# Transformer layer with latent attention, retention, squared-ReLU MLP and gated side input

A Trainium2 kernel in Tile, and a series of changes to it. Each change is traced through the code, then its result is given.

The kernel holds activations transposed, with features on partitions and 512 tokens along the free dimension, and runs a Python list of steps in order through `run_steps`. Weight chunks are fetched by `prepare`, most of them into `wraw` slots, and split by `load_chunk` into a high and a low F32R part, so that `mm3` forms each product from three matmuls into PSUM. Up to the MLP, activations rotate mostly through 45 `dyn` slots and 16 `keep` slots, and some partial results are parked in DRAM tiles by `aside` and read back later. Latent attention comes first, then retention with seven-product block multiplication and a gate, then the output projection, the MLP and the side input. Tile inserts the semaphores from the accesses to each tile, while matmuls and some other instructions are also held to program order by `keep_in_program_order`.

## The inputs

The reference program's inputs, by name, type and shape:

~~~text
x: float32 [1, 512, 1024]
p: float32 [1, 1, 512, 256]
positions: int32 [1, 512]
norm_mix: float32 [1, 1024]
w_in: float32 [1, 1024, 8896]
ret_norm: float32 [1, 2048]
q_lat_norm: float32 [1, 384]
kv_lat_norm: float32 [1, 256]
w_uq: float32 [1, 384, 1536]
w_ukv: float32 [1, 256, 2048]
q_norm: float32 [1, 192]
k_norm: float32 [1, 192]
w_br: float32 [1, 2048, 1024]
w_bm: float32 [1, 1024, 1024]
w_o: float32 [1, 1024, 1024]
norm_mlp: float32 [1, 1024]
w_up: float32 [1, 1024, 4096]
w_down: float32 [1, 4096, 1024]
norm_ple: float32 [1, 1024]
w_ple_gate: float32 [1, 1024, 1024]
w_ple: float32 [1, 256, 1024]
~~~

## The kernel

This version passes the check below. Parts that the changes do not touch are left out, as marked.

~~~python
from contextlib import ExitStack
import numpy as np
import concourse.bass as bass
import concourse.tile as tile
from concourse import mybir
from concourse._compat import with_exitstack
F32 = mybir.dt.float32
F32R = mybir.dt.float32r
I32 = mybir.dt.int32
AF = mybir.ActivationFunctionType
ALU = mybir.AluOpType
AX = mybir.AxisListType
P = 128
S = 512
D = 1024
RH, RQK, RV = 4, 256, 512
MH, NOPE, ROPE, VD = 8, 128, 64, 128
QL, KVL = 384, 256
QKD = NOPE + ROPE
DFF = 4096
EPS = 1e-6
O_RQ, O_RK, O_RV, O_RG, O_CQ, O_CKV, O_KR, O_GR, O_GM = 0, 1024, 2048, 4096, 6144, 6528, 6784, 6848, 7872
G_MIX, G_RET, G_QL, G_KVL, G_QN, G_QA, G_QB, G_KN, G_KR, G_MLP, G_PLE, G_N = (
    0, 8, 24, 27, 29, 30, 31, 32, 33, 34, 42, 50)
C_ID, C_MASK, C_IND, C_INVR, C_INVM, C_SGN, C_N = 0, 128, 256, 260, 261, 262, 263
NDYN, NKEEP, NW, NRAW, NDRAW, AHEAD, PREP, EARLY, PAD = 45, 16, 3, 6, 4, 1, 3, 1, 104
GROUPS = DFF // 1024
def _tiles(w, rows, cols):
    m = w[rows][:, cols]
    nk = m.shape[0] // P
    return m.reshape(nk, P, m.shape[1]).transpose(1, 0, 2).reshape(P, nk * m.shape[1])
def _rng(a, n):
    return np.arange(a, a + n)
def chunk_specs():
    spec = {}
    def add(key, name, rows, cols):
        spec[key] = (len(rows) // P * len(cols), lambda w: _tiles(w[name], rows, cols))
# ... lines 38 to 90 left out
def constants():
# ... lines 92 to 97 left out
    c[:, C_INVM] = np.tile(10000.0 ** (-np.arange(32, dtype=np.float64) / 32), 4)
    c[64:96, C_SGN] = -1.0
    c[96:128, C_SGN] = 1.0
    log_g = np.log1p(-np.exp2(-5.0 - np.arange(RH)))
    diff = (np.arange(640) - 128)[None, :] - np.arange(P)[:, None]
    dec = np.where(diff >= 0, np.exp(np.maximum(diff, 0)[None] * log_g[:, None, None]), 0.0) * RQK ** -0.5
    return c, dec.astype(np.float32)
@with_exitstack
def trunk_layer(ctx: ExitStack, tc: tile.TileContext, xT, pT, pos, gains, const, decay, wstream, outT):
    nc = tc.nc
    cpool = ctx.enter_context(tc.tile_pool(name="cpool", bufs=1))
    small = ctx.enter_context(tc.tile_pool(name="small", bufs=3))
    small.tile([P, PAD], F32, tag="pad", name="pad", bufs=1)
    wpool = ctx.enter_context(tc.tile_pool(name="wpool", bufs=NW))
    keep = ctx.enter_context(tc.tile_pool(name="keep", bufs=NKEEP))
    spill = ctx.enter_context(tc.tile_pool(name="spill", bufs=1, space=bass.MemoryType.DRAM))
    head = ctx.enter_context(ExitStack())
    hpool = head.enter_context(tc.tile_pool(name="hpool", bufs=1))
    dyn = head.enter_context(tc.tile_pool(name="dyn", bufs=NDYN))
    psum = head.enter_context(tc.tile_pool(name="psum", bufs=8, space=bass.MemoryType.PSUM))
    tail = ctx.enter_context(ExitStack())
    hpool.tile([P, 128], F32, tag="pad", name="hpad")
    TT, STT, TS = nc.vector.tensor_tensor, nc.vector.scalar_tensor_tensor, nc.vector.tensor_scalar
    ACT = nc.scalar.activation
    def MM(*a, **k):
        return tc.keep_in_program_order(nc.tensor.matmul(*a, **k))
    def T(name, dtype=F32):
        return dyn.tile([P, S], dtype, tag="t", name=name)
    def K(name, dtype=F32):
        return keep.tile([P, S], dtype, tag="k", name=name)
    def B(name):
        return psum.tile([P, S], F32, tag="ps", name=name)
    def sm(name, m=4, keep=False):
        return small.tile([P, m], F32, tag=name if keep else f"s_{name}", name=name, bufs=1 if keep else 2)
    cst = cpool.tile([P, C_N], F32, tag="cst", name="cst")
    gn = cpool.tile([P, G_N], F32, tag="gn", name="gn")
    ones = cpool.tile([P, 32], F32, tag="ones", name="ones")
    maskr = hpool.tile([P, 3 * P], F32R, tag="maskr", name="maskr")
    identr = hpool.tile([P, P], F32R, tag="identr", name="identr")
    ath = hpool.tile([P, 1408], F32R, tag="ath", name="ath")
    atl = hpool.tile([P, 1408], F32R, tag="atl", name="atl")
    ident = cst[:, C_ID:C_ID + P]
    def g(col):
        return gn[:, col:col + 1]
    def at(j):
        o, n = ((640, 512), (256, 384), (1152, 256), (0, 256))[j]
        return ath[:, o:o + n], atl[:, o:o + n]
    spec = chunk_specs()
    offset, o = {}, 0
    for key, (width, _) in spec.items():
        offset[key] = o
        o += P * width
    steps, wt = [], {}
    def step(key, fn, *args):
        steps.append((key, fn, args))
    def chunk(key):
        width, o = spec[key][0], offset[key]
        fetched.add(key)
        return wstream[o:o + P * width].rearrange("(p c) -> p c", p=P)
    dw, fetched = {}, set()
    def prepare(key):
        if key[0] == "sw":
            _, blk, p, c = key
            def more(raw, kb, fb):
                nc.gpsimd.dma_start(raw, chunk(("w", blk, kb, fb, c)), accum_op=ALU.add)
            if p in (6, 4):
                return more(dw[blk, "t", c], *((0, 0) if p == 6 else (1, 0)))
            kb, fb = {1: (0, 0), 7: (0, 1), 2: (1, 0), 5: (0, 1), 3: (1, 1)}[p]
            nm = f"{blk[0]}{blk[1]}{p}{c}"
            if p == 7 and blk[0] == "dn":
                raw = tail_pool["w"].tile([P, 1024], F32, tag="draw", name="dr_" + nm, bufs=NDRAW)
            else:
                raw = wpool.tile([P, 1024], F32, tag="wraw", name="wr_" + nm, bufs=NRAW)
            nc.sync.dma_start(raw, chunk(("w", blk, kb, fb, c)))
            dw[blk, "t" if p == 7 else p, c] = raw
            if p == 7:
                more(raw, 1, 1)
            elif p == 5:
                more(raw, 0, 0)
            return
        width = spec[key][0]
        nm = "_".join(str(x) for x in key)
        raw = wpool.tile([P, width], F32, tag="wraw", name="wr_" + nm, padded_shape=[P, 1024], bufs=NRAW)
        nc.sync.dma_start(raw, chunk(key))
        dw[key] = raw
    def load_chunk(key):
        sign = 1.0
        if key[0] == "sw":
            _, blk, p, c = key
            raw = dw[blk, "t" if p in (7, 6, 4) else p, c]
            nm = f"{blk[0]}{blk[1]}{p}{c}"
            if p in (1, 4) and blk[0] != "dn":
                sign = -1.0
        else:
            raw = dw[key]
            nm = "_".join(str(x) for x in key)
        width = raw.shape[-1]
        hi = wpool.tile([P, width], F32R, tag="whi", name="wh_" + nm, padded_shape=[P, 1024])
        lo = wpool.tile([P, width], F32R, tag="wlo", name="wl_" + nm, padded_shape=[P, 1024])
        ACT(hi, raw, AF.Copy, scale=sign)
        if sign > 0:
            TT(lo, raw, hi.bitcast(F32), op=ALU.subtract)
        else:
            STT(lo, raw, sign, hi.bitcast(F32), op0=ALU.mult, op1=ALU.subtract)
        wt[key] = (hi, lo)
    def run_steps():
        order = list(dict.fromkeys(k for k, _, _ in steps if k is not None))
        rank = {k: i for i, k in enumerate(order)}
        loaded = prepared = len(wt)
        for key, fn, args in steps:
            if key is not None:
                while loaded < min(len(order), rank[key] + 1 + AHEAD):
                    if prepared == loaded:
                        prepare(order[prepared])
                        prepared += 1
                    load_chunk(order[loaded])
                    loaded += 1
                while prepared < min(len(order), rank[key] + 1 + PREP) and (tail_pool or order[prepared][0] == "sw"):
                    prepare(order[prepared])
                    prepared += 1
                fn(wt[key], *args)
            else:
                fn(*args)
        assert fetched == set(spec), fetched ^ set(spec)
    def mm3(ps, stat, mov, first, last, **k):
        (sh, sl), (mh, ml) = stat, mov
        MM(ps, sl, mh, start=first, stop=False, **k)
        MM(ps, sh, ml, start=False, stop=False, **k)
        MM(ps, sh, mh, start=False, stop=last, **k)
    def cut(pair, a, n=P):
        return pair[0][:, a:a + n], pair[1][:, a:a + n]
    def split(src, name, scale=None, hi=None, lo=None):
        hi = T(name + "h", F32R) if hi is None else hi
        lo = T(name + "l", F32R) if lo is None else lo
        if scale is None:
            ACT(hi, src, AF.Copy)
            TT(lo, src, hi.bitcast(F32), op=ALU.subtract)
        else:
            ACT(hi, src, AF.Copy, scale=scale)
            STT(lo, src, scale, hi.bitcast(F32), op0=ALU.mult, op1=ALU.subtract)
        return hi, lo
    def proj(ps, acts, w, base=0, stride=P, k0=0, k1=None):
        n = len(acts)
        for k in range(k0, n if k1 is None else k1):
            mm3(ps, cut(w, base + (k - k0) * stride), acts[k], k == 0, k == n - 1)
        return ps
    def rsqrt(y, a, m):
        t = sm(f"nt{m}", m)
        TS(y.bitcast(I32), a.bitcast(I32), 1, None, op0=ALU.logical_shift_right)
        TS(y.bitcast(I32), y.bitcast(I32), -1, 0x5F3759DF, op0=ALU.mult, op1=ALU.add)
        for _ in range(3):
            TT(t, y, y, op=ALU.mult)
            STT(t, t, -0.5, a, op0=ALU.mult, op1=ALU.mult)
            STT(y, t, 1.5, y, op0=ALU.add, op1=ALU.mult)
    def stats(st, sq, rows=P, mov=None, first=True, last=True):
        mov = ones[0:rows, 0:1] if mov is None else mov
        for b in range(4):
            MM(st[:, b], sq[0:rows, b * P:b * P + P], mov, start=first and b == 0, stop=last and b == 3,
               skip_group_check=True)
    def blocks(ps, c):
        return ps[:, 0:4 * c].rearrange("p (b c) -> p b c", c=c)
    def bcast(ps, col):
        for b in range(4):
            MM(ps[:, b * P:b * P + P], col(b).to_broadcast((P, P)), ident, is_transpose=True, start=b == 0,
               stop=b == 3, skip_group_check=True)
        return ps
    V = {}
    def aside(name, t):
        d = spill.tile([P, S], F32, tag=name, name=name + "d")
        nc.sync.dma_start(d, t)
        return d
    nc.scalar.dma_start(gn, gains)
    posi = dyn.tile([P, S], I32, tag="t", name="posi")
    nc.gpsimd.dma_start(cst, const)
    nc.gpsimd.dma_start(posi, pos.partition_broadcast(P))
    xs, xg = [], []
    for k in range(8):
        t = T(f"x{k}")
        nc.sync.dma_start(t, xT[:, k])
        xs.append(t)
        if k < 3:
            prepare(("a1", k))
            load_chunk(("a1", k))
            xg.append(split(t, f"xg{k}", g(G_MIX + k)))
    nc.vector.memset(ones, 1.0)
    nc.vector.memset(ath[:, 0:P].bitcast(F32), 0.0)
    nc.vector.memset(atl[:, 0:P].bitcast(F32), 0.0)
    nc.vector.memset(maskr.bitcast(F32), 0.0)
    def first_products(w, k):
        if k == 0:
            V["pA"] = [B(f"pA{n}") for n in range(3)]
        if k >= 3:
            xg.append(split(xs[k], f"xg{k}", g(G_MIX + k)))
        for n in range(3):
            mm3(V["pA"][n], cut(w, n * P), xg[k], k == 0, k == 7)
        ACT(xs[k], xs[k], AF.Square)
        if k:
            TT(xs[0], xs[0], xs[k], op=ALU.add)
    def latent_kv():
        V["ckv"] = [
            split(V["pA"][n], None, g(G_KVL + n), hi=K(f"ckv{n}h", F32R), lo=K(f"ckv{n}l", F32R)) for n in range(2)]
        sq = [T(f"sqkv{n}") for n in range(2)]
        for n in range(2):
            ACT(sq[n], V["pA"][n], AF.Square)
        sqk, kz = T("sqkr"), T("kz")
        ACT(sqk[0:ROPE], V["pA"][2][0:ROPE], AF.Square)
        ACT(kz, V["pA"][2], AF.Copy, scale=g(G_KR))
        TT(sq[0], sq[0], sq[1], op=ALU.add)
        V.update(sqkv=sq[0], sqkr=sqk, kz=kz)
    def latent_q(w, n):
        ps = proj(B(f"pcq{n}"), xg, w)
        V.setdefault("cq", []).append(
            split(ps, None, g(G_QL + n), hi=K(f"cq{n}h", F32R), lo=K(f"cq{n}l", F32R)))
        sq = T(f"sqcq{n}")
        ACT(sq, ps, AF.Square)
        if n:
            TT(V["sqcq"], V["sqcq"], sq, op=ALU.add)
        else:
            V["sqcq"] = sq
    def mean_rsqrt(name, st, n):
        a, r = sm(name + "a"), sm(name, keep=True)
        TS(a, st.rearrange("p b c -> p (b c)"), 1.0 / n, EPS, op0=ALU.mult, op1=ALU.add)
        rsqrt(r, a, 4)
        return r, a
    def x_stats():
        st = blocks(B("stx"), 1)
        stats(st, xs[0])
        V["rx"], _ = mean_rsqrt("rx", st, D)
        V["rx2"] = sm("rx2", keep=True)
        TT(V["rx2"], V["rx"], V["rx"], op=ALU.mult)
    def kv_stats():
        rx, rx2 = V["rx"], V["rx2"]
        pr = bcast(B("prx"), lambda b: rx[:, b:b + 1])
        V["rbc"] = T("rbc")
        ACT(V["rbc"], pr, AF.Copy)
# ... lines 333 to 349 left out
    def q_stats():
        st = blocks(B("stcq"), 1)
        stats(st, V["sqcq"])
        acq, rcq = sm("acq"), sm("rcq")
        TT(acq, st[:, :, 0], V["rx2"], op=ALU.mult)
        TS(acq, acq, 1.0 / QL, EPS, op0=ALU.mult, op1=ALU.add)
        rsqrt(rcq, acq, 4)
        TT(rcq, rcq, V["rx"], op=ALU.mult)
        for i in (2, 3):
            TT(V["f2"][:, :, i], rcq, rcq, op=ALU.mult)
            TS(V["f1"][:, :, i], rcq, QKD ** -0.5, None, op0=ALU.mult)
    def trig(name, posf, inv):
        ang, kf, c_, s_ = T(name + "a"), T(name + "k"), T(name + "c"), T(name + "s")
        TS(ang, posf, inv, None, op0=ALU.mult)
        TS(kf, ang, 1.0 / (2 * np.pi), 12582912.0, op0=ALU.mult, op1=ALU.add)
        TS(kf, kf, 12582912.0, None, op0=ALU.subtract)
        rest = 2 * np.pi
        for bits in (7, 7, 7, 0):
# ... lines 368 to 375 left out
    def mask_parts():
        ACT(maskr[:, P:2 * P], cst[:, C_MASK:C_MASK + P], AF.Copy)
        ACT(identr, ident, AF.Copy)
    def sincos(ang, c_, s_):
        tc.keep_in_program_order(ACT(s_, ang, AF.Sin))
        tc.keep_in_program_order(ACT(c_, ang, AF.Sin, scale=0.5))
        ACT(c_, c_, AF.Square)
        TS(c_, c_, -2.0, 1.0, op0=ALU.mult, op1=ALU.add)
        return c_, s_
    def angles():
        posf = T("posf")
        nc.vector.tensor_copy(posf, posi)
        V["posf"] = posf
        V["am"] = trig("tm", posf, cst[:, C_INVM:C_INVM + 1])
    def tables():
        V["cm"], V["sn"] = sincos(*V["am"])
    def ret_angles():
        V["ar"] = trig("tr", V["posf"], cst[:, C_INVR:C_INVR + 1])
    def ret_sincos():
        V["cr"], V["sr"] = sincos(*V["ar"])
    def rotary_key():
        prh = bcast(B("prho"), lambda b: V["rho"][:, b:b + 1])
        t1, t2, kr, kz = T("t1"), T("t2"), T("krot"), V["kz"]
        TT(t1[0:64], kz[0:64], V["cm"][0:64], op=ALU.mult)
        STT(t2[0:64], kz[64:128], cst[64:128, C_SGN:C_SGN + 1], V["sn"][64:128], op0=ALU.mult, op1=ALU.mult)
        TT(t1[0:64], t1[0:64], t2[0:64], op=ALU.add)
        TT(kr[0:64], t1[0:64], prh[0:64], op=ALU.mult)
        TT(kr[64:128], t1[0:64], prh[0:64], op=ALU.mult)
        V["kp"] = split(kr, "kp")
    H = [dict() for _ in range(MH)]
    zm, mo = [None] * 8, [None] * MH
    def kq_head(w, h):
        for key, acts, base, gain in (("k", V["ckv"], 0, G_KN), ("q", V["cq"], 2 * P, G_QN)):
            ps = proj(B(f"p{key}{h}"), acts, w, base)
            H[h][key] = split(ps, f"{key}{h}", g(gain))
            H[h]["sq" + key] = T(f"sq{key}{h}")
            ACT(H[h]["sq" + key], ps, AF.Square)
    def value_pair(w, p):
        v = []
        for bb in range(2):
# ... lines 416 to 428 left out
    def query_rotary(w, gq):
        V["pa"] = proj(B(f"pqa{gq}"), V["cq"], w, 0, 2 * P)
        V["pb"] = proj(B(f"pqb{gq}"), V["cq"], w, P, 2 * P)
    def rotary_out(gq):
# ... lines 433 to 446 left out
        for i in range(4):
            t = dyn.tile([P, S], F32R, tag="qp", name=f"qp{gq}{i}", bufs=6)
# ... lines 449 to 452 left out
    def rotary_stats(gq):
        st = blocks(B(f"sqr{gq}"), 4)
        stats(st, V["sa"], mov=cst[:, C_IND:C_IND + 4])
        for i in range(2):
            ad = sm(f"ad{i}", 16).rearrange("p (b c) -> p b c", c=4)
            for c in range(2):
                nc.vector.tensor_copy(ad[:, :, c], V["skr"])
            TT(ad[:, :, 2:4], st[:, :, 2 * i:2 * i + 2], V["f2"][:, :, 2:4], op=ALU.mult)
            V["ad", 2 * gq + i] = ad
    def pair_sums(p):
        ps = B(f"sums{p}")
        for i, (h, key) in enumerate(((2 * p, "sqk"), (2 * p + 1, "sqk"), (2 * p, "sqq"), (2 * p + 1, "sqq"))):
            MM(ps[32 * i:32 * i + 32], ones, H[h][key], start=True, stop=True, tile_position=(0, 32 * i),
               skip_group_check=True)
        V["sums", p] = T(f"sums{p}")
        ACT(V["sums", p], ps, AF.Copy)
# ... lines 469 to 485 left out
    def head_factor(h):
        d = H[h]
        pb = bcast(B(f"pbk{h}"), lambda b: d["rk"][:, b])
        d["kf"] = T(f"kf{h}")
        ACT(d["kf"], pb, AF.Copy)
    def scores(h):
# ... lines 492 to 497 left out
        for b in range(4):
# ... lines 499 to 512 left out
            nc.vector.tensor_tensor_reduce(out=p, in0=ps[:, 0:used], in1=d["kf"][:, 0:used], scale=1.0, scalar=-3e38,
                                           op0=ALU.mult, op1=ALU.max, accum_out=mx[:, b:b + 1])
            cols.append(p)
        for b0, b1 in ((0, 2), (2, 4)):
            TT(ng[:, b0:b1], mx[:, b0:b1], d["nsc"][:, b0:b1], op=ALU.mult)
            for b in range(b0, b1):
                ACT(cols[b], cols[b], AF.Exp, bias=ng[:, b:b + 1], scale=d["rq"][:, b], accum_out=sums[:, b:b + 1])
            nc.vector.reciprocal(rs[:, b0:b1], sums[:, b0:b1])
            for b in range(b0, b1):
                TS(cols[b], cols[b], rs[:, b:b + 1], None, op0=ALU.mult)
        d["p"] = cols
    def transposes(h):
        pr = H[h]["p"]
        for nm, js, dst in (("a", (3, 1), 128), ("b", (0,), 640), ("c", (2,), 1152)):
            ps = B(f"pt{h}{nm}")
            o = 0
            for j in js:
                for b in range(j, 4):
                    MM(ps[:, o:o + P], pr[b][:, j * P:j * P + P], ident, is_transpose=True, start=o == 0,
                       stop=j == js[-1] and b == 3, skip_group_check=True)
                    o += P
            split(ps[:, 0:o], None, hi=ath[:, dst:dst + o], lo=atl[:, dst:dst + o])
    def attend(h):
        ps = B(f"mo{h}")
        for j in range(4):
            N = max(256, (4 - j) * P)
            mm3(ps[:, S - N:S], H[h]["v"][j], at(j), j == 0, j == 3)
        mo[h] = T(f"mo{h}")
        ACT(mo[h], ps, AF.Copy)
    gate_ps = {}
    def gate_m(w, n, half):
        if half == 0:
            gate_ps[n] = B(f"gm{n}")
        proj(gate_ps[n], xg, w, k0=4 * half, k1=4 * half + 4)
        if half == 1:
            t = T(f"zm{n}")
            TT(t, gate_ps[n], V["rbc"], op=ALU.mult)
            zm[n] = aside(f"zm{n}", t)
    def mo_split(h):
        mo[h] = split(mo[h], f"mos{h}", hi=K(f"mos{h}h", F32R), lo=K(f"mos{h}l", F32R))
    def branch_m(w, n):
        t = T(f"gb{n}")
        nc.sync.dma_start(t, zm[n])
        ps = proj(B(f"bm{n}"), mo, w)
        tc.keep_in_program_order(ACT(t, t, AF.Sigmoid))
        TT(t, t, ps, op=ALU.mult)
        zm[n] = aside(f"am{n}", t)
    ret, sgr, mixed = [None] * 8, [None] * 8, [None] * 8
    R = [dict(rog=[None] * 4, og=[]) for _ in range(RH)]
    xr, xn, XS = [], [], {}
    def norm_x(k):
        t = T(f"xr{k}")
        nc.sync.dma_start(t, xT[:, k])
        STT(t, t, g(G_MIX + k), V["rbc"], op0=ALU.mult, op1=ALU.mult)
        xr.append(t)
        xn.append(split(t, f"xn{k}"))
    def x_operands():
        lo_, hi_ = slice(0, 256), slice(256, 512)
        for p, k0, cs in ((1, 0, lo_), (2, 4, lo_), (4, 4, hi_)):
            XS[p] = [(xn[k0 + k][0][:, cs], xn[k0 + k][1][:, cs]) for k in range(4)]
        def keep_split(p, c, t):
            hl = split(t, None, hi=K(f"s{p}{c}h", F32R), lo=K(f"s{p}{c}l", F32R))
            XS.setdefault(p, []).extend(cut(hl, kk * 256, 256) for kk in range(2))
        ts = [T(f"sx{c}") for c in range(2)]
        for p in (7, 6, 5, 3):
            for c in range(2):
                t = T(f"sy{c}") if p == 5 else ts[c]
                for kk in range(2):
                    k, o = 2 * c + kk, t[:, kk * 256:kk * 256 + 256]
                    if p == 7:
                        TT(o, xr[k][:, hi_], xr[k][:, lo_], op=ALU.subtract)
                    elif p == 6:
                        TT(o, xr[4 + k][:, hi_], o, op=ALU.subtract)
                    elif p == 5:
                        TT(o, xr[k][:, hi_], xr[4 + k][:, hi_], op=ALU.subtract)
                    else:
                        TT(o, xr[4 + k][:, lo_], o, op=ALU.subtract)
                keep_split(p, c, t)
    CHAIN = {1: "a", 6: "a", 5: "a", 3: "a", 7: "c", 4: "c", 2: "b"}
    def seven_out(c, p, ps, name):
        if p in (1, 7, 6):
            to = {1: 11, 7: 22, 6: 21}[p]
            c[to] = T(f"{name}{to}")
            ACT(c[to], ps, AF.Copy, scale=1.0 if p == 7 else -1.0)
            return None
        if p == 3:
            return 12, ps
        to = {2: 11, 5: 22, 4: 21}[p]
        TT(c[to], c[to], ps, op=ALU.subtract if p == 4 else ALU.add)
        return to, c[to]
    rvps, rvc = {}, {}
    def ret_v(w, q, p, c):
# ... lines 605 to 609 left out
        for k in range(2):
            for i in range(2):
                mm3(rvps[ch][i], cut(XS[p][2 * c + k], i * P), cut(w, k * S, S), p in (1, 7, 2) and c + k == 0,
                    c + k == 2, skip_group_check=True)
        if c == 1:
            for i in range(2):
                done = seven_out(rvc["c"][i], p, rvps[ch][i], f"cv{q}{i}_")
                if done:
                    blk, t = done
                    R[2 * q + blk % 10 - 1].setdefault("v", [None] * 4)[2 * (blk // 10 - 1) + i] = split(t, f"rv{q}{blk}{i}")
    def ret_qk(w, h, key, n, half=None):
        d = R[h]
        if half is None:
            ps = proj(B(f"{key}{h}{n}"), xn, w)
        else:
            if half == 0:
                d["half"] = B(f"{key}{h}{n}")
            ps = proj(d["half"], xg, w, k0=4 * half, k1=4 * half + 4)
            if half == 0:
                return
# ... lines 630 to 634 left out
        else:
            a0, b0 = d[key]
            TT(a0, a0, a, op=ALU.subtract)
            TT(b0, b0, b, op=ALU.add)
            if half is not None:
                TT(a0, a0, V["rbc"], op=ALU.mult)
                TT(b0, b0, V["rbc"], op=ALU.mult)
            d[key] = (split(a0, f"{key}x{h}"), split(b0, f"{key}y{h}"))
    def ret_scores(h):
        d = R[h]
        dec = hpool.tile([P, 640], F32, tag="dec", name=f"dec{h}")
        tc.keep_in_program_order(nc.sync.dma_start(dec, decay[h]))
        for j in range(4):
            N = max(256, (4 - j) * P)
            ps = B(f"rs{h}{j}")
            for c in range(2):
                mm3(ps[:, 0:N], cut(d["rk"][c], j * P), cut(d["rq"][c], S - N, N), c == 0, c == 1)
            s32 = T(f"s{h}{j}")
            d0 = P + S - N - j * P
            TT(s32[:, 0:N], ps[:, 0:N], dec[:, d0:d0 + N], op=ALU.mult)
            split(s32[:, 0:N], None, hi=at(j)[0], lo=at(j)[1])
    def ret_attend(h):
        d = R[h]
        for m in range(4):
            ps = B(f"ro{h}{m}")
            for j in range(4):
                N = max(256, (4 - j) * P)
                mm3(ps[:, S - N:S], cut(d["v"][j], m * P), at(j), j == 0, j == 3)
            t, sq = T(f"og{h}{m}"), T(f"sqo{h}{m}")
            ACT(t, ps, AF.Copy, scale=g(G_RET + 4 * h + m))
            d["og"].append(t)
            ACT(sq, ps, AF.Square)
            if m:
                TT(d["sq"], d["sq"], sq, op=ALU.add)
            else:
                d["sq"] = sq
    def ret_stats(h):
        st = blocks(B(f"so{h}"), 1)
        stats(st, R[h]["sq"])
        R[h]["r"], _ = mean_rsqrt(f"ro{h}", st, RV)
    def ret_factor(h):
        r = R[h]["r"]
        R[h]["bc"] = bcast(B(f"pbo{h}"), lambda b: r[:, b:b + 1])
        for m in range(4):
            TT(R[h]["og"][m], R[h]["og"][m], R[h]["bc"], op=ALU.mult)
    rgps = {}
    def ret_gate(w, h, p):
        ch, d = CHAIN[p], R[h]
        if p in (1, 7, 2):
            rgps[ch] = B(f"rg{h}{p}")
        ps = rgps[ch]
        for o in range(2):
            for k in range(4):
                mm3(ps[:, o * 256:o * 256 + 256], cut(w, k * 256 + o * P), XS[p][k], p in (1, 7, 2) and o + k == 0,
                    o == 1 and k == 3, skip_group_check=True)
        done = seven_out(d.setdefault("z", {}), p, ps, f"z{h}_")
        if done:
            blk, z = done
            sg = T(f"sg{h}{blk}")
            tc.keep_in_program_order(ACT(sg, z, AF.Sigmoid))
            if blk == 12:
                d["z"][12] = T(f"z{h}_12")
            TT(d["z"][blk], z, sg, op=ALU.mult)
    def ret_gated(h):
        d = R[h]
        for m in range(4):
            for r in range(2):
                cs, z = slice(r * 256, r * 256 + 256), d["z"][10 * (r + 1) + 1 + m // 2]
                TT(d["og"][m][:, cs], d["og"][m][:, cs], z[:, m % 2 * 256:m % 2 * 256 + 256], op=ALU.mult)
            d["rog"][m] = split(d["og"][m], f"rog{h}{m}")
    def branch_r(w, h, half):
        for i in range(2):
            n = 2 * half + i
            ps = proj(B(f"br{h}{n}"), R[h]["rog"], w, i * P, 2 * P)
            if h < RH - 1:
                t = T(f"rt{h}{n}")
                ACT(t, ps, AF.Copy)
                if h == 0:
                    ret[n] = aside(f"ret{n}", t)
                else:
                    nc.gpsimd.dma_start(ret[n], t, accum_op=ALU.add)
            else:
                TT(ret[n], ret[n], ps, op=ALU.add)
    def reload(n):
        for l, nm in ((ret, "re"), (zm, "ze")):
            t = T(f"{nm}{n}")
            nc.sync.dma_start(t, l[n])
            l[n] = t
    def gate_r(w, n, half=None):
        if half is None:
            ps = proj(B(f"gr{n}"), xn, w)
        else:
            if half == 0:
                gate_ps["r", n] = B(f"gr{n}")
            ps = proj(gate_ps["r", n], xg, w, k0=4 * half, k1=4 * half + 4)
            if half == 0:
                return
# ... lines 732 to 736 left out
    def mix(n):
        if n < EARLY:
            ACT(sgr[n], sgr[n], AF.Sigmoid)
        TT(ret[n], ret[n], sgr[n], op=ALU.mult)
        TT(ret[n], ret[n], zm[n], op=ALU.add)
        mixed[n] = split(ret[n], f"mix{n}")
    x2g, x3g = [], [None] * 8
    x2d = spill.tile([P, 8, S], F32, tag="x2d", name="x2d")
    tail_pool = {}
    def out_proj(w, n):
        t = T(f"xr{n}")
        nc.sync.dma_start(t, xT[:, n])
        ps = proj(B(f"wo{n}"), mixed, w)
        TT(t, t, ps, op=ALU.add)
        nc.sync.dma_start(x2d[:, n], t)
        x2g.append(split(t, f"x2g{n}", g(G_MLP + n), hi=K(f"x2g{n}h", F32R), lo=K(f"x2g{n}l", F32R)))
        sq = T(f"sq2{n}") if n else keep.tile([P, S], F32, tag="sum", name="sq2", bufs=1)
        ACT(sq, t, AF.Square)
# ... lines 755 to 758 left out
    def open_tail():
        head.close()
        t = tail.enter_context
        tail_pool["a"] = t(tc.tile_pool(name="tacts", bufs=1, reuse_waits="tile"))
        tail_pool["w"] = t(tc.tile_pool(name="tw", bufs=NDRAW, reuse_waits="tile"))
        tail_pool["p"] = t(tc.tile_pool(name="tpsum", bufs=4, space=bass.MemoryType.PSUM, reuse_waits="tile"))
        V["stx2"] = PP("stx2")
    def PP(name):
        return tail_pool["p"].tile([P, 2, S], F32, tag="pp", name=name)
    def A(name, shape, tag, bufs, dtype=F32):
        return tail_pool["a"].tile([P, *shape], dtype, tag=tag, name=name, bufs=bufs)
    def token_stats(name, key):
        st = blocks((V["stx2"] if name == "x2" else PP("st" + name))[:, 0], 1)
        stats(st, V[key])
        V["r" + name], _ = mean_rsqrt("r" + name, st, D)
    def token_factor(name):
        pb = bcast(PP("pb" + name)[:, 0], lambda b: V["r" + name][:, b:b + 1])
        V["bc" + name] = keep.tile([P, S], F32, tag="bc", name="bc" + name, bufs=1)
        ACT(V["bc" + name], pb, AF.Copy)
    up_ps, F, X = {}, {}, {}
    def up(w, gg, n):
        if n % 2 == 0:
            up_ps[gg, n // 2] = PP(f"up{gg}{n}")
        proj(up_ps[gg, n // 2][:, n % 2], x2g, w)
    def up_out(gg, pair):
        if pair % 2 == 0:
            F[gg, pair // 2] = A(f"f{gg}{pair // 2}", (4, S), "f", 4)
        u, ps = F[gg, pair // 2][:, pair % 2 * 2:pair % 2 * 2 + 2], up_ps[gg, pair]
        for i in range(2):
            STT(u[:, i], ps[:, i], 0.0, V["bcx2"], op0=ALU.max, op1=ALU.mult)
        ACT(u, u, AF.Square)
    def xsplit(gg, p, src, scale=None):
        hi = A(f"ch{gg}{p}", (4, 256), "ch", 3, F32R)
        lo = A(f"cl{gg}{p}", (4, 256), "cl", 3, F32R)
        X[gg, p] = split(src, None, scale, hi=hi, lo=lo)
# ... lines 794 to 796 left out
        def tmp(nm):
            return A(f"{nm}_{gg}", (4, 256), "cs", 2)
# ... lines 799 to 817 left out
    def down(w, gg, p, c):
        if c == 0:
            dps[p] = dps[onto[p]] if p in onto else PP(f"dn{gg}{p}")
        hi, lo = X[gg, p]
        for k in range(2):
            for i in range(2):
                cs = slice(i * P, i * P + P)
                mm3(dps[p][:, i], (hi[:, 2 * c + k, cs], lo[:, 2 * c + k, cs]), cut(w, k * S, S),
                    p not in onto and c + k == 0, c + k == 2, skip_group_check=True)
    def down_out(gg, p):
        if "d" not in dps:
            dps["d"] = [A(f"d{h}", (2, D), "d", 2) for h in range(2)]
        d = dps["d"]
        c11, c12, c21, c22 = d[0][:, :, 0:S], d[0][:, :, S:D], d[1][:, :, 0:S], d[1][:, :, S:D]
        to, sign = {1: (c11, -1), 7: (c22, 1), 6: (c21, -1), 2: (c11, 1), 5: (c22, 1), 4: (c21, -1), 3: (c12, 1)}[p]
        if gg == 0 and p in (1, 7, 6, 3):
            ACT(to, dps[p], AF.Copy, scale=float(sign))
        else:
            TT(to, to, dps[p], op=ALU.add if sign > 0 else ALU.subtract)
    def ple_in():
        t = A("praw", (2, S), "cs", 2)
        nc.sync.dma_start(t, pT)
        V["pph"] = A("pph", (2, S), "pph", 1, F32R)
        V["ppl"] = A("ppl", (2, S), "ppl", 1, F32R)
        split(t, None, hi=V["pph"], lo=V["ppl"])
    pw, x3 = [], []
    def ple(w, n):
        if n % 2 == 0:
            V["pw"] = A(f"pw{n // 2}", (4, S), "f", 4)
        t, ps = V["pw"][:, n % 2 * 2:n % 2 * 2 + 2], PP(f"pw{n}")
        for i in range(2):
            proj(ps[:, i], [(V["pph"][:, k], V["ppl"][:, k]) for k in range(2)], w, (n % 2 * 2 + i) * P, 4 * P)
        ACT(t, ps, AF.Copy)
        pw.extend([t[:, 0], t[:, 1]])
    def reload_x2():
        for j in range(2):
            t = A(f"x3{j}", (4, S), "x3" if j else "f", 1 if j else 4)
            nc.sync.dma_start(t, x2d[:, 4 * j:4 * j + 4])
            x3.append(t)
    def turn(n):
# ... lines 858 to 863 left out
        for i in range(2):
            x3g[2 * n + i] = split(t[:, i], None, g(G_PLE + 2 * n + i), hi=K(f"x3g{2 * n + i}h", F32R),
                                   lo=K(f"x3g{2 * n + i}l", F32R))
        sq = A(f"sq3{n}", (2, S), "cs", 2)
        ACT(sq, t, AF.Square)
        if n == 0:
# ... lines 870 to 872 left out
        if n == 3:
            V["sq3"] = keep.tile([P, S], F32, tag="sum", name="sq3", bufs=1)
            TT(V["sq3"], V["sq3p"][:, 0], V["sq3p"][:, 1], op=ALU.add)
    pg_ps = {}
    def ple_gate(w, n, part=None, cuts=1):
        N = S // cuts
        if n not in pg_ps:
            pg_ps[n] = [PP(f"pg{n}{c}")[:, 0, 0:N] for c in range(cuts)]
        for c, ps in enumerate(pg_ps[n]):
            for k in range(8) if part is None else range(4 * part, 4 * part + 4):
                mm3(ps, cut(w, k * P), cut(x3g[k], c * N, N), k == 0, k == 7)
    def ple_out(n):
        N = S // len(pg_ps[n])
        z = A(f"zg{n}", (S,), "z", 2)
        for c, ps in enumerate(pg_ps[n]):
            cs = slice(c * N, c * N + N)
            TT(z[:, cs], ps, V["bcx3"][:, cs], op=ALU.mult)
            ACT(z[:, cs], z[:, cs], AF.Sigmoid)
            TT(z[:, cs], z[:, cs], pw[n][:, cs], op=ALU.mult)
            TT(z[:, cs], z[:, cs], x3[n // 4][:, n % 4, cs], op=ALU.add)
            nc.sync.dma_start(outT[n * P:n * P + P, cs], z[:, cs])
    fillers = [(("gm", n, half), gate_m, n, half) for n in range(8) for half in range(2)]
    fillers += [((key, 0, n, half), ret_qk, 0, key, n, half) for key in ("rq", "rk") for n in range(2) for half in range(2)]
    fillers += [(("gr", n, half), gate_r, n, half) for n in range(EARLY) for half in range(2)]
    def fill(n=1):
        for _ in range(n):
            if fillers and fillers[0][0] is None:
                step(*fillers.pop(0))
            if fillers:
                step(*fillers.pop(0))
    for k in range(8):
        step(("a1", k), first_products, k)
    step(None, latent_kv)
    step(("cq", 0), latent_q, 0)
# ... lines 907 to 911 left out
    step(("cq", 2), latent_q, 2)
    fill(2)
    step(None, rotary_key)
    step(None, q_stats)
    step(("v", 0), value_pair, 0)
    step(("qr", 0), query_rotary, 0)
    step(("kq", 0), kq_head, 0)
    step(None, mask_parts)
    step(("kq", 1), kq_head, 1)
    step(None, rotary_out, 0)
    fill(3)
    step(None, rotary_stats, 0)
    step(None, pair_sums, 0)
    fill(1)
    step(None, pair_stats, 0)
    fill(2)
    step(None, ret_angles)
    step(None, ret_sincos)
    step(None, head_factor, 0)
    step(None, head_factor, 1)
    for h in range(MH):
        p, more = h // 2, h + 2 < MH
        step(None, scores, h)
        if h % 2 == 0:
            if more:
                step(("kq", h + 2), kq_head, h + 2)
            else:
                fill(2)
            if h:
                step(None, attend, h - 1)
            if more:
                step(("kq", h + 3), kq_head, h + 3)
            else:
                fill(1)
            if h == 2:
                step(("qr", 1), query_rotary, 1)
            step(None, transposes, h)
            if h == 2:
                step(None, rotary_out, 1)
            fill(1)
        else:
            if more:
                if h == 3:
                    step(None, rotary_stats, 1)
                step(None, pair_sums, p + 1)
                step(("v", p + 1), value_pair, p + 1)
                step(None, pair_stats, p + 1)
            else:
                fill(1)
            step(None, attend, h - 1)
            fill(1)
            step(None, transposes, h)
            if more:
                step(None, head_factor, h + 1)
                step(None, head_factor, h + 2)
            fill(1)
        for i in range(3 if h >= 6 else 0):
            step(None, mo_split, 3 * (h - 6) + i)
    fill(1)
    step(None, attend, MH - 1)
    step(None, mo_split, MH - 2)
    fill(len(fillers))
    step(None, mo_split, MH - 1)
    for n in range(8):
        step(("bm", n), branch_m, n)
        step(None, norm_x, n)
    step(None, x_operands)
    for h in range(RH):
        for key in ("rq", "rk"):
            for n in range(2 if h else 0):
                step((key, h, n), ret_qk, h, key, n)
        left = [(("br", h - 1, k), branch_r, h - 1, k) for k in range(4 if h else 0)]
        for p in (1, 7, 2, 6, 5, 4, 3) if h % 2 == 0 else ():
            for c in range(2):
                step(("sw", ("rv", h // 2), p, c), ret_v, h // 2, p, c)
            if left:
                step(*left.pop(0))
        for st in left:
            step(*st)
        for p in (1, 7):
            step(("sw", ("rg", h), p, 0), ret_gate, h, p)
        step(None, ret_scores, h)
        for p in (2, 6):
            step(("sw", ("rg", h), p, 0), ret_gate, h, p)
        step(None, ret_attend, h)
        step(("sw", ("rg", h), 5, 0), ret_gate, h, 5)
        step(None, ret_stats, h)
        for p in (4, 3):
            step(("sw", ("rg", h), p, 0), ret_gate, h, p)
        step(None, ret_factor, h)
        step(None, ret_gated, h)
    for n in range(8):
        step(None, reload, n)
    for n in range(EARLY, EARLY + 2):
        step(("gr", n), gate_r, n)
    for k in range(4):
        step(("br", RH - 1, k), branch_r, RH - 1, k)
        step(None, mix, 2 * k)
        for n in (EARLY + 2 * k + 2, EARLY + 2 * k + 3):
            if n < 8:
                step(("gr", n), gate_r, n)
        step(None, mix, 2 * k + 1)
    for n in range(8):
        step(("o", n), out_proj, n)
    step(None, open_tail)
    def up_pair(gg, pair):
        for n in (2 * pair, 2 * pair + 1):
            step(("up", gg, n), up, gg, n)
            if (gg, n) == (0, 0):
                step(None, token_stats, "x2", "sq2")
            elif (gg, n) == (0, 1):
                step(None, token_factor, "x2")
        step(None, up_out, gg, pair)
# ... lines 1025 to 1029 left out
    for gg in range(GROUPS):
        u = 0
        for p in seq if gg + 1 < GROUPS else [1, 7, 2, "u", 6, "u", 5, 4, 3]:
# ... lines 1033 to 1044 left out
            if p != 3:
                step(None, combine, gg, order[i + 1])
            elif gg + 1 < GROUPS:
                step(None, combine, gg + 1, 1)
            if gg == GROUPS - 1 and p == 6:
# ... lines 1050 to 1073 left out
def _host(inputs):
# ... lines 1075 to 1077 left out
    def cols(a):
        return np.ascontiguousarray(a.reshape(-1, P).T)
    qa, qb = v["q_norm"][128:160], v["q_norm"][160:192]
    ka, kb = v["k_norm"][128:160], v["k_norm"][160:192]
    gains = np.concatenate([
        cols(v["norm_mix"]), cols(v["ret_norm"]), cols(v["q_lat_norm"]), cols(v["kv_lat_norm"]),
        v["q_norm"][:128, None], np.tile(qa, 4)[:, None], np.tile(qb, 4)[:, None],
        v["k_norm"][:128, None], np.concatenate([ka, kb, kb, ka])[:, None],
        cols(v["norm_mlp"]), cols(v["norm_ple"])], axis=1)
    const, dec = constants()
    stream = np.concatenate([fn(w).reshape(-1) for _, fn in chunk_specs().values()])
    return {
        "xT": np.ascontiguousarray(x.T.reshape(8, P, S).transpose(1, 0, 2)),
        "pT": np.ascontiguousarray(np.asarray(inputs["p"])[0, 0].T.reshape(2, P, S).transpose(1, 0, 2)),
        "pos": np.ascontiguousarray(np.asarray(inputs["positions"])[0]),
# ... lines 1093 to 1097 left out
def kernel(**inputs):
    import concourse.bacc as _bacc
    from concourse.bass_utils import run_bass_kernel_spmd as _run
    arrays = _host(inputs)
    nc = _bacc.Bacc("TRN2", target_bir_lowering=False, num_devices=1)
    args = [nc.dram_tensor(n, a.shape, mybir.dt.from_np(a.dtype), kind="ExternalInput").ap() for n, a in arrays.items()]
    args.append(nc.dram_tensor("outT", (D, S), F32, kind="ExternalOutput").ap())
    with tile.TileContext(nc) as tc:
        trunk_layer(tc, *args)
    r = _run(nc, [arrays], core_ids=[0])
    return np.ascontiguousarray(r.results[0]["outT"].T)[None]
~~~

## The check

Each version is built for the chip and then run in the instruction-level simulator with its race detector on. The run must end, and the outputs must be finite and agree with the reference within bounds. A version can fail by a data race (a PSUM bank conflict among them), a semaphore race, a deadlock, NaN or inf, wrong values, a read of memory that it has not written, or a refusal by the build. The simulator fills memory that was never written with NaN and refuses most reads of bytes that still belong to an earlier tile. Tile gives a tile its slot at its first write; tiles of one tag take their slots in the order in which the code first writes them, while other ready work may be reordered; a deadlock over slots is found when the kernel is built.

## Change 1, to the kernel above

This one passes the check and is taken as given; a later change starts from it.

~~~diff
--- before.py
+++ after.py
@@ -945,11 +945,20 @@
                 fill(1)
             if h == 2:
                 step(("qr", 1), query_rotary, 1)
+            if h == 0:
+                fill(1)
             step(None, transposes, h)
             if h == 2:
                 step(None, rotary_out, 1)
-            fill(1)
-        else:
+            if h:
+                fill(1)
+        else:
+            if more:
+                step(None, pair_sums, p + 1)
+                step(("v", p + 1), value_pair, p + 1)
+            else:
+                fill(1)
+            step(None, attend, h - 1)
             if more:
                 if h == 3:
                     step(None, rotary_stats, 1)
~~~

## Change 2, on top of change 1

This one passes the check and is taken as given; some later changes start from it.

~~~diff
--- before.py
+++ after.py
@@ -178,7 +178,7 @@
         width = spec[key][0]
         nm = "_".join(str(x) for x in key)
         raw = wpool.tile([P, width], F32, tag="wraw", name="wr_" + nm, padded_shape=[P, 1024], bufs=NRAW)
-        nc.sync.dma_start(raw, chunk(key))
+        tc.keep_in_program_order(nc.sync.dma_start(raw, chunk(key))) if key[0] == "a1" else nc.sync.dma_start(raw, chunk(key))
         dw[key] = raw
     def load_chunk(key):
         sign = 1.0
@@ -566,28 +566,30 @@
         STT(t, t, g(G_MIX + k), V["rbc"], op0=ALU.mult, op1=ALU.mult)
         xr.append(t)
         xn.append(split(t, f"xn{k}"))
-    def x_operands():
+    def x_operand(p):
         lo_, hi_ = slice(0, 256), slice(256, 512)
-        for p, k0, cs in ((1, 0, lo_), (2, 4, lo_), (4, 4, hi_)):
+        if p in (1, 2, 4):
+            k0, cs = {1: (0, lo_), 2: (4, lo_), 4: (4, hi_)}[p]
             XS[p] = [(xn[k0 + k][0][:, cs], xn[k0 + k][1][:, cs]) for k in range(4)]
-        def keep_split(p, c, t):
-            hl = split(t, None, hi=K(f"s{p}{c}h", F32R), lo=K(f"s{p}{c}l", F32R))
-            XS.setdefault(p, []).extend(cut(hl, kk * 256, 256) for kk in range(2))
-        ts = [T(f"sx{c}") for c in range(2)]
-        for p in (7, 6, 5, 3):
-            for c in range(2):
-                t = T(f"sy{c}") if p == 5 else ts[c]
-                for kk in range(2):
-                    k, o = 2 * c + kk, t[:, kk * 256:kk * 256 + 256]
-                    if p == 7:
-                        TT(o, xr[k][:, hi_], xr[k][:, lo_], op=ALU.subtract)
-                    elif p == 6:
-                        TT(o, xr[4 + k][:, hi_], o, op=ALU.subtract)
-                    elif p == 5:
-                        TT(o, xr[k][:, hi_], xr[4 + k][:, hi_], op=ALU.subtract)
-                    else:
-                        TT(o, xr[4 + k][:, lo_], o, op=ALU.subtract)
-                keep_split(p, c, t)
+            return
+        if p == 7:
+            V["sx"] = [T(f"sx{c}") for c in range(2)]
+        XS[p] = []
+        for c in range(2):
+            t = T(f"sy{c}") if p == 5 else V["sx"][c]
+            for kk in range(2):
+                k, o = 2 * c + kk, t[:, kk * 256:kk * 256 + 256]
+                if p == 7:
+                    TT(o, xr[k][:, hi_], xr[k][:, lo_], op=ALU.subtract)
+                elif p == 6:
+                    TT(o, xr[4 + k][:, hi_], o, op=ALU.subtract)
+                elif p == 5:
+                    TT(o, xr[k][:, hi_], xr[4 + k][:, hi_], op=ALU.subtract)
+                else:
+                    TT(o, xr[4 + k][:, lo_], o, op=ALU.subtract)
+            new = T if p == 7 else K
+            hl = split(t, None, hi=new(f"s{p}{c}h", F32R), lo=new(f"s{p}{c}l", F32R))
+            XS[p].extend(cut(hl, kk * 256, 256) for kk in range(2))
     CHAIN = {1: "a", 6: "a", 5: "a", 3: "a", 7: "c", 4: "c", 2: "b"}
     def seven_out(c, p, ps, name):
         if p in (1, 7, 6):
@@ -672,11 +674,6 @@
         st = blocks(B(f"so{h}"), 1)
         stats(st, R[h]["sq"])
         R[h]["r"], _ = mean_rsqrt(f"ro{h}", st, RV)
-    def ret_factor(h):
-        r = R[h]["r"]
-        R[h]["bc"] = bcast(B(f"pbo{h}"), lambda b: r[:, b:b + 1])
-        for m in range(4):
-            TT(R[h]["og"][m], R[h]["og"][m], R[h]["bc"], op=ALU.mult)
     rgps = {}
     def ret_gate(w, h, p):
         ch, d = CHAIN[p], R[h]
@@ -701,7 +698,13 @@
             for r in range(2):
                 cs, z = slice(r * 256, r * 256 + 256), d["z"][10 * (r + 1) + 1 + m // 2]
                 TT(d["og"][m][:, cs], d["og"][m][:, cs], z[:, m % 2 * 256:m % 2 * 256 + 256], op=ALU.mult)
-            d["rog"][m] = split(d["og"][m], f"rog{h}{m}")
+    def ret_factor(h):
+        d, r = R[h], R[h]["r"]
+        bc = bcast(B(f"pbo{h}"), lambda b: r[:, b:b + 1])
+        for m in range(4):
+            TT(d["og"][m], d["og"][m], bc, op=ALU.mult)
+            new = K if m < 2 else T
+            d["rog"][m] = split(d["og"][m], None, hi=new(f"rog{h}{m}h", F32R), lo=new(f"rog{h}{m}l", F32R))
     def branch_r(w, h, half):
         for i in range(2):
             n = 2 * half + i
@@ -962,33 +965,38 @@
             if more:
                 if h == 3:
                     step(None, rotary_stats, 1)
-                step(None, pair_sums, p + 1)
-                step(("v", p + 1), value_pair, p + 1)
                 step(None, pair_stats, p + 1)
-            else:
-                fill(1)
-            step(None, attend, h - 1)
             fill(1)
             step(None, transposes, h)
+            fill(1)
             if more:
                 step(None, head_factor, h + 1)
                 step(None, head_factor, h + 2)
-            fill(1)
         for i in range(3 if h >= 6 else 0):
             step(None, mo_split, 3 * (h - 6) + i)
     fill(1)
     step(None, attend, MH - 1)
     step(None, mo_split, MH - 2)
     fill(len(fillers))
+    step(None, norm_x, 0)
+    step(None, norm_x, 1)
     step(None, mo_split, MH - 1)
     for n in range(8):
         step(("bm", n), branch_m, n)
-        step(None, norm_x, n)
-    step(None, x_operands)
+        if n < 2:
+            step(None, norm_x, 2 + n)
+        elif n == 2:
+            step(None, x_operand, 7)
+        elif n < 7:
+            step(None, norm_x, n + 1)
+    for p in (1, 2, 6, 5, 4, 3):
+        step(None, x_operand, p)
     for h in range(RH):
         for key in ("rq", "rk"):
             for n in range(2 if h else 0):
                 step((key, h, n), ret_qk, h, key, n)
+                if (key, n) == ("rq", 0):
+                    step(None, ret_factor, h - 1)
         left = [(("br", h - 1, k), branch_r, h - 1, k) for k in range(4 if h else 0)]
         for p in (1, 7, 2, 6, 5, 4, 3) if h % 2 == 0 else ():
             for c in range(2):
@@ -1007,12 +1015,13 @@
         step(None, ret_stats, h)
         for p in (4, 3):
             step(("sw", ("rg", h), p, 0), ret_gate, h, p)
-        step(None, ret_factor, h)
         step(None, ret_gated, h)
     for n in range(8):
         step(None, reload, n)
     for n in range(EARLY, EARLY + 2):
         step(("gr", n), gate_r, n)
+        if n == EARLY:
+            step(None, ret_factor, RH - 1)
     for k in range(4):
         step(("br", RH - 1, k), branch_r, RH - 1, k)
         step(None, mix, 2 * k)
~~~

## Change 3, to the kernel above

~~~diff
--- before.py
+++ after.py
@@ -701,6 +701,11 @@
             for r in range(2):
                 cs, z = slice(r * 256, r * 256 + 256), d["z"][10 * (r + 1) + 1 + m // 2]
                 TT(d["og"][m][:, cs], d["og"][m][:, cs], z[:, m % 2 * 256:m % 2 * 256 + 256], op=ALU.mult)
+    def ret_factor(h):
+        d, r = R[h], R[h]["r"]
+        bc = bcast(B(f"pbo{h}"), lambda b: r[:, b:b + 1])
+        for m in range(4):
+            TT(d["og"][m], d["og"][m], bc, op=ALU.mult)
             d["rog"][m] = split(d["og"][m], f"rog{h}{m}")
     def branch_r(w, h, half):
         for i in range(2):
~~~

A second `ret_factor` is defined after `ret_gated`, and the split that fills `rog` now stands in it, while the step list is left as it was. Two things are to be checked: whether `og` carries both the norm factor and the gate when `rog` is split from it, and whether every `rog` entry is filled before `branch_r` reads it.

The name `ret_factor` is bound twice inside `trunk_layer`, and the `step(None, ret_factor, h)` line stands below both definitions, so every step holds the second one. For each head the list still reads `step(None, ret_factor, h)` and then `step(None, ret_gated, h)`. The first step multiplies `og[m]` by `bc` and at once splits it into `rog[m]`, a pair of separate `dyn` tiles. The second multiplies `og[m]` in place by `z`, the product of the projection and its sigmoid. Tile makes that write wait for the split's reads, so `rog` holds the norm factor and never the gate.

All four entries of `rog` are filled by `ret_factor`, and `branch_r` for head h comes in the next head's steps, or after the loop for the last head. The order of filling and reading is therefore right, and no `None` reaches `proj`.

What `proj` reads is ungated. Each element lacks its factor `z`, the gated `og` has no reader, and the error passes through `ret`, `mix` and `out_proj` into `outT` as finite but wrong numbers.

Verdict: it gives wrong values.

Result: the version gave wrong values.

~~~text
output 0 (1, 512, 1024): relative error 1.028e+00 (under 2e-2 is asked for); farthest at (0, 200, 414): -44.689369201660156 for 48.23296356201172
~~~

## Change 4, on top of change 2

~~~diff
--- before.py
+++ after.py
@@ -203,7 +203,7 @@
     def run_steps():
         order = list(dict.fromkeys(k for k, _, _ in steps if k is not None))
         rank = {k: i for i, k in enumerate(order)}
-        loaded = prepared = len(wt)
+        loaded, prepared = len(wt), len(dw)
         for key, fn, args in steps:
             if key is not None:
                 while loaded < min(len(order), rank[key] + 1 + AHEAD):
@@ -264,21 +264,22 @@
     V = {}
     def aside(name, t):
         d = spill.tile([P, S], F32, tag=name, name=name + "d")
-        nc.sync.dma_start(d, t)
+        nc.gpsimd.dma_start(d, t)
         return d
-    nc.scalar.dma_start(gn, gains)
     posi = dyn.tile([P, S], I32, tag="t", name="posi")
-    nc.gpsimd.dma_start(cst, const)
-    nc.gpsimd.dma_start(posi, pos.partition_broadcast(P))
     xs, xg = [], []
     for k in range(8):
-        t = T(f"x{k}")
-        nc.sync.dma_start(t, xT[:, k])
-        xs.append(t)
-        if k < 3:
+        xs.append(T(f"x{k}"))
+        tc.keep_in_program_order(nc.scalar.dma_start(xs[k], xT[:, k]))
+        if k == 0:
+            tc.keep_in_program_order(nc.scalar.dma_start(gn, gains))
+        if k < 6:
             prepare(("a1", k))
-            load_chunk(("a1", k))
-            xg.append(split(t, f"xg{k}", g(G_MIX + k)))
+    tc.keep_in_program_order(nc.sync.dma_start(cst, const))
+    tc.keep_in_program_order(nc.sync.dma_start(posi, pos.partition_broadcast(P)))
+    for k in range(3):
+        load_chunk(("a1", k))
+        xg.append(split(xs[k], f"xg{k}", g(G_MIX + k)))
     nc.vector.memset(ones, 1.0)
     nc.vector.memset(ath[:, 0:P].bitcast(F32), 0.0)
     nc.vector.memset(atl[:, 0:P].bitcast(F32), 0.0)
~~~

Six a1 chunks are fetched at the start in kept order, `prepared` starts from `len(dw)`, the x, `cst` and `posi` loads change queues and are kept in order with the `gn` load, and `aside` issues from gpsimd. Two things are to be checked: whether the kept a1 transfers can all obtain `wraw` slots without a circular wait, and whether `run_steps` prepares and loads each chunk once from the new counters.

In the version it starts from, a1 transfers carry `keep_in_program_order`. Six are traced among the x loads, ahead of every matmul, and take the six `wraw` slots at first use. The eight x tiles and `posi` take nine of 45 `dyn` slots, and `gn` and `cst` have their own tags, so no kept transfer there waits for a slot. The transfer of a1 6 stands after the matmuls of step 4 and can take the slot of a1 0; a1 7 can take that of a1 1. Both are released by the `ACT` and `TT` of `load_chunk` calls traced before the first matmul, which use first-use `whi` and `wlo` slots. The matmuls ahead of them need `whi` and `wlo` slots that matmuls of earlier steps free. Each awaited release lies earlier in the code, so no circle closes.

`len(wt)` is 3 and `len(dw)` is 6. Steps 2 to 4 only load a1 3, 4 and 5, since `prepared` is still ahead. At step 5 both counters are 6, so a1 6 is prepared and loaded, and at step 6 a1 7. `order` holds no key twice and each counter moves by one, so later chunks are also taken once.

Verdict: it passes the check.

Result: the version passed the check.

## Change 5, on top of change 2

~~~diff
--- before.py
+++ after.py
@@ -178,7 +178,7 @@
         width = spec[key][0]
         nm = "_".join(str(x) for x in key)
         raw = wpool.tile([P, width], F32, tag="wraw", name="wr_" + nm, padded_shape=[P, 1024], bufs=NRAW)
-        tc.keep_in_program_order(nc.sync.dma_start(raw, chunk(key))) if key[0] == "a1" else nc.sync.dma_start(raw, chunk(key))
+        nc.sync.dma_start(raw, chunk(key))
         dw[key] = raw
     def load_chunk(key):
         sign = 1.0
@@ -264,21 +264,22 @@
     V = {}
     def aside(name, t):
         d = spill.tile([P, S], F32, tag=name, name=name + "d")
-        nc.sync.dma_start(d, t)
+        nc.gpsimd.dma_start(d, t)
         return d
-    nc.scalar.dma_start(gn, gains)
     posi = dyn.tile([P, S], I32, tag="t", name="posi")
-    nc.gpsimd.dma_start(cst, const)
-    nc.gpsimd.dma_start(posi, pos.partition_broadcast(P))
     xs, xg = [], []
     for k in range(8):
-        t = T(f"x{k}")
-        nc.sync.dma_start(t, xT[:, k])
-        xs.append(t)
-        if k < 3:
+        xs.append(T(f"x{k}"))
+        tc.keep_in_program_order(nc.scalar.dma_start(xs[k], xT[:, k]))
+        if k == 0:
+            tc.keep_in_program_order(nc.scalar.dma_start(gn, gains))
+        if k < 6:
             prepare(("a1", k))
-            load_chunk(("a1", k))
-            xg.append(split(t, f"xg{k}", g(G_MIX + k)))
+    tc.keep_in_program_order(nc.sync.dma_start(cst, const))
+    tc.keep_in_program_order(nc.sync.dma_start(posi, pos.partition_broadcast(P)))
+    for k in range(3):
+        load_chunk(("a1", k))
+        xg.append(split(xs[k], f"xg{k}", g(G_MIX + k)))
     nc.vector.memset(ones, 1.0)
     nc.vector.memset(ath[:, 0:P].bitcast(F32), 0.0)
     nc.vector.memset(atl[:, 0:P].bitcast(F32), 0.0)
~~~

The a1 fetches lose their kept order and six go out at the start, the x, `cst` and `posi` loads change queues and are kept in order with the `gn` load, and `aside` issues from gpsimd; both `run_steps` counters still start at `len(wt)`. Two things are to be checked: whether those counters agree with `dw` so that `wraw` slots are always released, and whether the kept transfers admit a schedule without a circular wait.

The opening loop leaves six entries in `dw`, while `loaded = prepared = len(wt)` gives 3 and 3. Steps 2, 3 and 4 therefore find `prepared == loaded` and call `prepare` for a1 3, 4 and 5 a second time. Each call takes a new `wraw` tile, fills it from the same `wstream` range and replaces `dw[key]`, so `load_chunk` splits the same values. The earlier tiles of those chunks have one access, their own transfer, and are released when it ends. The slots of a1 0, 1 and 2 are released by their two reads in `load_chunk`, traced before `run_steps`. All six slots thus come free without any later step, and `fetched` is a set, so a repeated key leaves the closing assertion true.

The kept x loads and `posi` write nine of 45 `dyn` slots, and `gn` and `cst` write their own `cpool` tags, each at first use. None waits for a slot. The kept matmuls of step 0 follow them and need only first-use PSUM tiles and `xg` tiles and split chunks built from transfers already traced, so the change adds no circle to the kept order.

Verdict: it passes the check.

Result: the version passed the check.
